# Deeper product ring and later Pool start for the ScalarE/Pool share of the 31-tap depthwise convolution

A Trainium2 kernel in raw Bass, reviewed for correctness before it was run.

## The reference

~~~python
import jax, jax.numpy as jnp
from jax import lax
import numpy as np
D_MODEL = 1024
BATCH = 1
SEQ = 512
DEPTH = 2
CHUNK = 128
A_GROUPS = 4
A_GROUP_DIM = 128
A_WIDTH = A_GROUPS * A_GROUP_DIM
DIL_WINDOWS = (128, 512, 2048)
DIL_RATES = (1, 4, 16)
N_DIL = 3
B_HEADS = 8
B_HEAD_DIM = 64
B_WIDTH = B_HEADS * B_HEAD_DIM
ROPE_DIM = B_HEAD_DIM // 4
ROPE_THETA = 500000.0
C_WIDTH = 512
C_KERNEL = 31
D_WIDTH = 512
D_KERNEL = 3
D_FF = -(-8 * D_MODEL // (3 * 256)) * 256
EPS = 1e-6
NEG_INF = -1e30
AB_IN = 2 * A_WIDTH + 3 * N_DIL * B_HEADS * B_HEAD_DIM
AB_OUT = A_WIDTH + B_WIDTH
CD_IN = 2 * C_WIDTH + 3 * D_WIDTH
CD_OUT = C_WIDTH + D_WIDTH
N_AB = (DEPTH + 1) // 2
N_CD = DEPTH // 2
kernel_name = 'hybrid_gmlp_dilattn_conformer_shortconv'
def rms_norm(x, g):
    xf = x.astype(jnp.float32)
    y = xf * lax.rsqrt(jnp.mean(xf * xf, axis=-1, keepdims=True) + EPS)
    return (y * g.astype(jnp.float32)).astype(x.dtype)
def layer_norm(x, g, b):
    xf = x.astype(jnp.float32)
    xc = xf - jnp.mean(xf, axis=-1, keepdims=True)
    y = xc * lax.rsqrt(jnp.mean(xc * xc, axis=-1, keepdims=True) + EPS)
    return (y * g.astype(jnp.float32) + b.astype(jnp.float32)).astype(x.dtype)
def apply_rope(x, pos):
    half = ROPE_DIM // 2
    inv_freq = ROPE_THETA ** (-jnp.arange(half, dtype=jnp.float32) * 2.0 / ROPE_DIM)
    ang = pos[:, None] * inv_freq[None, :]
    cos = jnp.cos(ang)[None, :, None, :]
    sin = jnp.sin(ang)[None, :, None, :]
    xf = x.astype(jnp.float32)
    x1 = xf[..., :half]
    x2 = xf[..., half:ROPE_DIM]
    out = jnp.concatenate([x1 * cos - x2 * sin, x1 * sin + x2 * cos, xf[..., ROPE_DIM:]], axis=-1)
    return out.astype(x.dtype)
def causal_depthwise_conv(x, w):
    k, c = w.shape
    return lax.conv_general_dilated(
        x, w.astype(x.dtype)[:, None, :], window_strides=(1,), padding=[(k - 1, 0)],
        dimension_numbers=('NWC', 'WIO', 'NWC'), feature_group_count=c)
def chunked_spatial_gating(u, v, w_s, b_s):
    bn, s, _ = u.shape
    nc = s // CHUNK
    vg = v.reshape(bn, nc, CHUNK, A_GROUPS, A_GROUP_DIM)
    causal = jnp.tril(jnp.ones((CHUNK, CHUNK), dtype=bool))
    w = jnp.where(causal[None], w_s, 0.0).astype(v.dtype)
    mixed = jnp.einsum('gts,bnsgc->bntgc', w, vg) + b_s.T.astype(v.dtype)[None, None, :, :, None]
    return u * mixed.reshape(bn, s, A_WIDTH)
def dilated_group_attention(q, k, v, rate, n_back):
    bn, s, h, dh = q.shape
    span = rate * n_back
    s_pad = -(-s // span) * span
    length = s_pad // rate
    nb = length // n_back
    def to_blocks(t):
        t = jnp.pad(t, ((0, 0), (0, s_pad - s), (0, 0), (0, 0)))
        t = t.reshape(bn, length, rate, h, dh).transpose(0, 2, 1, 3, 4)
        return t.reshape(bn, rate, nb, n_back, h, dh)
    def with_prev(t):
        prev = jnp.pad(t[:, :, :-1], ((0, 0), (0, 0), (1, 0), (0, 0), (0, 0), (0, 0)))
        return jnp.concatenate([prev, t], axis=3)
    qb = to_blocks(q)
    kk = with_prev(to_blocks(k))
    vv = with_prev(to_blocks(v))
    scores = jnp.einsum('brnqhd,brnkhd->brnhqk', qb.astype(jnp.float32),
                        kk.astype(jnp.float32)) * (dh ** -0.5)
    qi = jnp.arange(n_back)[:, None]
    kj = jnp.arange(2 * n_back)[None, :]
    dist = qi + n_back - kj
    band = (dist >= 0) & (dist <= n_back)
    exists = (jnp.arange(nb)[:, None, None] > 0) | (kj[None] >= n_back)
    mask = band[None] & exists
    scores = jnp.where(mask[None, None, :, None], scores, NEG_INF)
    lse = jax.nn.logsumexp(scores, axis=-1)
    probs = jnp.exp(scores - lse[..., None])
    out = jnp.einsum('brnhqk,brnkhd->brnqhd', probs, vv.astype(jnp.float32))
    out = out.reshape(bn, rate, length, h, dh).transpose(0, 2, 1, 3, 4).reshape(bn, s_pad, h, dh)[:, :s]
    lse = lse.transpose(0, 1, 2, 4, 3).reshape(bn, rate, length, h)
    lse = lse.transpose(0, 2, 1, 3).reshape(bn, s_pad, h)[:, :s]
    return out, lse
def mixer_ab(h, w_in, sgu_g, sgu_b, sgu_w, sgu_bias, q_g, k_g, w_out):
    bn, s, _ = h.shape
    proj = h @ w_in
    a = jax.nn.gelu(proj[..., :2 * A_WIDTH], approximate=False)
    u, v = a[..., :A_WIDTH], a[..., A_WIDTH:]
    a_out = chunked_spatial_gating(u, layer_norm(v, sgu_g, sgu_b), sgu_w, sgu_bias)
    qkv = proj[..., 2 * A_WIDTH:].reshape(bn, s, 3, N_DIL, B_HEADS, B_HEAD_DIM)
    pos = jnp.arange(s, dtype=jnp.float32)
    outs, lses = [], []
    for g in range(N_DIL):
        q = apply_rope(rms_norm(qkv[:, :, 0, g], q_g[g]), pos)
        k = apply_rope(rms_norm(qkv[:, :, 1, g], k_g[g]), pos)
        o, l = dilated_group_attention(q, k, qkv[:, :, 2, g], DIL_RATES[g], DIL_WINDOWS[g] // DIL_RATES[g])
        outs.append(o)
        lses.append(l)
    wts = jax.nn.softmax(jnp.stack(lses), axis=0)
    b_out = jnp.sum(wts[..., None] * jnp.stack(outs), axis=0).astype(h.dtype).reshape(bn, s, B_WIDTH)
    return jnp.concatenate([a_out, b_out], axis=-1) @ w_out
def mixer_cd(h, w_in, conv_c_w, conv_c_b, c_ln_g, c_ln_b, conv_d_w, w_out):
    proj = h @ w_in
    c = proj[..., :C_WIDTH] * jax.nn.sigmoid(proj[..., C_WIDTH:2 * C_WIDTH])
    c = causal_depthwise_conv(c, conv_c_w) + conv_c_b.astype(c.dtype)
    c = jax.nn.silu(layer_norm(c, c_ln_g, c_ln_b))
    gate_b, gate_c, hv = jnp.split(proj[..., 2 * C_WIDTH:], 3, axis=-1)
    d = gate_b * causal_depthwise_conv(gate_c * hv, conv_d_w)
    return jnp.concatenate([c, d], axis=-1) @ w_out
def swiglu(h, w_gate, w_up, w_down):
    return (jax.nn.silu(h @ w_gate) * (h @ w_up)) @ w_down
def setup_inputs(seed: int = 0) -> dict:
    key = jax.random.key(seed)
    ks = jax.random.split(key, 24)
    f32 = jnp.float32
    def nrm(k, shape, scale):
        return jax.random.normal(k, shape, f32) * scale
    def gain(k, shape):
        return 1.0 + 0.05 * jax.random.normal(k, shape, f32)
    return {
        'x': jax.random.normal(ks[0], (BATCH, SEQ, D_MODEL), f32),
        'ab_norm_g': gain(ks[1], (N_AB, D_MODEL)),
        'ab_w_in': nrm(ks[2], (N_AB, D_MODEL, AB_IN), D_MODEL ** -0.5),
        'sgu_norm_g': gain(ks[3], (N_AB, A_WIDTH)),
        'sgu_norm_b': nrm(ks[4], (N_AB, A_WIDTH), 0.02),
        'sgu_w': nrm(ks[5], (N_AB, A_GROUPS, CHUNK, CHUNK), 0.5 * CHUNK ** -0.5),
        'sgu_bias': gain(ks[6], (N_AB, A_GROUPS, CHUNK)),
        'q_norm_g': gain(ks[7], (N_AB, N_DIL, B_HEAD_DIM)),
        'k_norm_g': gain(ks[8], (N_AB, N_DIL, B_HEAD_DIM)),
        'ab_w_out': nrm(ks[9], (N_AB, AB_OUT, D_MODEL), AB_OUT ** -0.5),
        'cd_norm_g': gain(ks[10], (N_CD, D_MODEL)),
        'cd_w_in': nrm(ks[11], (N_CD, D_MODEL, CD_IN), D_MODEL ** -0.5),
        'conv_c_w': nrm(ks[12], (N_CD, C_KERNEL, C_WIDTH), C_KERNEL ** -0.5),
        'conv_c_b': nrm(ks[13], (N_CD, C_WIDTH), 0.02),
        'c_ln_g': gain(ks[14], (N_CD, C_WIDTH)),
        'c_ln_b': nrm(ks[15], (N_CD, C_WIDTH), 0.02),
        'conv_d_w': nrm(ks[16], (N_CD, D_KERNEL, D_WIDTH), D_KERNEL ** -0.5),
        'cd_w_out': nrm(ks[17], (N_CD, CD_OUT, D_MODEL), CD_OUT ** -0.5),
        'ffn_norm_g': gain(ks[18], (DEPTH, D_MODEL)),
        'ffn_w_gate': nrm(ks[19], (DEPTH, D_MODEL, D_FF), D_MODEL ** -0.5),
        'ffn_w_up': nrm(ks[20], (DEPTH, D_MODEL, D_FF), D_MODEL ** -0.5),
        'ffn_w_down': nrm(ks[21], (DEPTH, D_FF, D_MODEL), D_FF ** -0.5),
    }
def reference(x, ab_norm_g, ab_w_in, sgu_norm_g, sgu_norm_b, sgu_w, sgu_bias, q_norm_g, k_norm_g,
              ab_w_out, cd_norm_g, cd_w_in, conv_c_w, conv_c_b, c_ln_g, c_ln_b, conv_d_w, cd_w_out,
              ffn_norm_g, ffn_w_gate, ffn_w_up, ffn_w_down):
    for layer in range(DEPTH):
        i = layer // 2
        if layer % 2 == 0:
            h = rms_norm(x, ab_norm_g[i])
            x = x + mixer_ab(h, ab_w_in[i], sgu_norm_g[i], sgu_norm_b[i], sgu_w[i], sgu_bias[i],
                             q_norm_g[i], k_norm_g[i], ab_w_out[i])
        else:
            h = rms_norm(x, cd_norm_g[i])
            x = x + mixer_cd(h, cd_w_in[i], conv_c_w[i], conv_c_b[i], c_ln_g[i], c_ln_b[i],
                             conv_d_w[i], cd_w_out[i])
        h = rms_norm(x, ffn_norm_g[layer])
        x = x + swiglu(h, ffn_w_gate[layer], ffn_w_up[layer], ffn_w_down[layer])
    return x
_drawn_inputs = setup_inputs
def setup_inputs(seed=0):
    import zlib
    import numpy as np
    out = dict(_drawn_inputs(seed))
    spreads = {}
    factors = {'sgu_norm_g': 5.646,
     'sgu_norm_b': 26.966,
     'q_norm_g': 8.0,
     'k_norm_g': 8.0,
     'conv_c_b': 4.637,
     'c_ln_g': 3.362,
     'c_ln_b': 8.0,
     'sgu_bias': 3.072}
    for name, (base, spread) in spreads.items():
        noise = np.random.default_rng([zlib.crc32(name.encode()), seed]).standard_normal(out[name].shape)
        drawn = base * np.exp(spread * noise) if base else spread * noise
        out[name] = __import__('jax').numpy.asarray(drawn.astype(out[name].dtype))
    for name, factor in factors.items():
        out[name] = (out[name] * factor).astype(out[name].dtype)
    return out
~~~

## The kernel before

This version passed the check below.

Parts that the change does not touch are left out, as marked.

~~~python
from contextlib import ExitStack
import concourse.bass as bass
from concourse import mybir
F32 = mybir.dt.float32
F32R = mybir.dt.float32r
I32 = mybir.dt.int32
ALU = mybir.AluOpType
ACT = mybir.ActivationFunctionType
P = 128
T = 512
D = 1024
KD = D // P
FF = 2816
NF = FF // P
TB = T // P
HALF = NF // 2
PAIRS = 4
NB_SLOTS = 9
A_SLOTS = 8
AB_SLOTS = A_SLOTS + NB_SLOTS * PAIRS + NB_SLOTS
GU_SLOTS = 2 * NF
DN_SLOTS = 2 * KD
CD_SLOTS = 20
CDO_SLOTS = 8
C_TAPS = 31
D_TAPS = 3
KEYS = T + 2 * P
EPS = 1e-6
MAGIC = 1597463007.0
BIG = 3.0e38
S_PAIR = A_SLOTS
S_FFN0 = AB_SLOTS
S_DN0 = S_FFN0 + GU_SLOTS
S_CD = S_DN0 + DN_SLOTS
S_FFN1 = S_CD + CD_SLOTS + CDO_SLOTS
S_DN1 = S_FFN1 + GU_SLOTS
V_QK = 0
V_AB, V_F0, V_CD, V_F1 = 6, 14, 22, 30
V_CW = 38
V_CB = V_CW + 4 * C_TAPS
V_LG = V_CB + 4
V_LB = V_LG + 4
V_DW = V_LB + 4
V_SG = V_DW + 4 * D_TAPS
V_SB = V_SG + 4
V_N = V_SB + 4
C_ID = 0
C_HM = 128
C_1024 = 130
C_512 = 131
C_AVG = 132
C_ONES = C_AVG + 128
C_N = C_ONES + 128
MISC = 2
SC = 3
PT = 5
WSUM = 5
OB = 7
STAT, BC = 7, 6
def build(nc, x_cls, x_nat, w_ab, w_dn0, w_cd, w_dn1, vecs_d, consts_d, sgu_bias_d, sguw_d, masks_d, rope_d, out):
    with ExitStack() as ctx:
        def alloc(c, name, shape, dt=F32):
            return c.enter_context(nc.sbuf_tensor(name, shape, dt))
        def sem(name):
            return ctx.enter_context(nc.semaphore(name))
        xres = alloc(ctx, "xres", [P, KD, T])
        xg_hi = alloc(ctx, "xg_hi", [P, KD, T], F32R)
        xg_lo = alloc(ctx, "xg_lo", [P, KD, T], F32R)
        raw = alloc(ctx, "raw", [P, 4 * HALF * P])
        split = alloc(ctx, "split", [P, 48 * P], F32R)
        rstd_b = alloc(ctx, "rstd_b", [P, T])
        sq_acc = alloc(ctx, "sq_acc", [P, T])
        sq_buf = alloc(ctx, "sq_buf", [P, 2, T])
        tmp = alloc(ctx, "tmp", [P, 2, T])
        vecs = alloc(ctx, "vecs", [P, V_N])
        consts = alloc(ctx, "consts", [P, C_N])
        rstd_t = alloc(ctx, "rstd_t", [P, TB])
        rstd_t2 = alloc(ctx, "rstd_t2", [P, TB])
        st_m = alloc(ctx, "st_m", [P, 16])
        st_y = alloc(ctx, "st_y", [P, 16])
        st_t = alloc(ctx, "st_t", [P, 16])
        st_h = alloc(ctx, "st_h", [P, 16])
        nmax = alloc(ctx, "nmax", [P, 2])
        den = alloc(ctx, "den", [P, 2])
        rden = alloc(ctx, "rden", [P, 2])
        gate_cell = alloc(ctx, "gate_cell", [P, 1])
        ident = consts[:, C_ID:C_ID + P]
        with ExitStack() as ab:
            cat_hi = alloc(ab, "cat_hi", [P, KD, T], F32R)
            cat_lo = alloc(ab, "cat_lo", [P, KD, T], F32R)
            rope = alloc(ab, "rope", [P, 2, T])
            qk_next = alloc(ab, "qk_next", [P, 6, T])
            qk_cur = alloc(ab, "qk_cur", [P, 6, T])
            v_raw = alloc(ab, "v_raw", [P, 3, T])
            wide = alloc(ab, "wide", [P, 2 * T])
            with ExitStack() as a:
                vg = alloc(a, "vg", [P, 4, T])
                u = alloc(a, "u", [P, 4, T])
                sguw = alloc(a, "sguw", [P, 4, P])
                sgu_bias = alloc(a, "sgu_bias", [P, 4, P])
                gate_bias = alloc(a, "gate_bias", [P, 4, P])
                ln_scale = alloc(a, "ln_scale", [P, TB])
                ln_shift = alloc(a, "ln_shift", [P, TB])
                bn = alloc(a, "bn", [P, TB, 6])
                mv = alloc(a, "mv", [P, TB, 2])
            with ExitStack() as b:
                masks = alloc(b, "masks", [P, TB, KEYS])
                sm = alloc(b, "sm", [P, KEYS])
                prob = alloc(b, "prob", [P, KEYS])
                prob_t = alloc(b, "prob_t", [P, KEYS])
                v_cur = alloc(b, "v_cur", [P, 3, TB, P])
        with ExitStack() as ffn:
            h_hi = alloc(ffn, "h_hi", [P, NF, T], F32R)
            h_lo = alloc(ffn, "h_lo", [P, NF, T], F32R)
            g_act = alloc(ffn, "g_act", [P, 2, T])
        with ExitStack() as cd:
            ccat_hi = alloc(cd, "ccat_hi", [P, KD, T], F32R)
            ccat_lo = alloc(cd, "ccat_lo", [P, KD, T], F32R)
            c_in = alloc(cd, "c_in", [P, 4, T])
            c_acc = alloc(cd, "c_acc", [P, 4, T])
            c_gate = alloc(cd, "c_gate", [P, 2, T])
            c_sig = alloc(cd, "c_sig", [P, 2, T])
            d_y = alloc(cd, "d_y", [P, 2, T])
            d_z = alloc(cd, "d_z", [P, 2, T])
            d_out = alloc(cd, "d_out", [P, 2, T])
            prods = alloc(cd, "prods", [P, 3, T])
        ps = ctx.enter_context(nc.psum_tensor("ps", [P, 8, T], F32))
        scores = ps[:, SC:SC + 2, :].rearrange("p b t -> p (b t)")[:, 0:KEYS]
        probsT = ps[:, PT:PT + 2, :].rearrange("p b t -> p (b t)")[:, 0:KEYS]
        x_loaded = [sem(f"x_loaded_{k}") for k in range(KD)]
        vecs_loaded, xnat_loaded, const_loaded, a_loaded, rope_loaded, masks_loaded = (
            sem(n) for n in ("vecs_loaded", "xnat_loaded", "const_loaded", "a_loaded", "rope_loaded", "masks_loaded"))
        raw3 = [sem(f"raw3_{i}") for i in range(3)]
        raw4 = [sem(f"raw4_{i}") for i in range(4)]
        hi_ready, lo_ready, slot_done = sem("hi_ready"), sem("lo_ready"), sem("slot_done")
        dve = sem("dve")
        xh_ready, xg_ready, sq_ready, sq_used = sem("xh_ready"), sem("xg_ready"), sem("sq_ready"), sem("sq_used")
        stat_ready, rstd_tok, bc_ready, rstd_ready = (
            sem(n) for n in ("stat_ready", "rstd_tok", "bc_ready", "rstd_ready"))
        a_lin, gelu_done, sguw_masked, vt_ready, ln_ready, mix_ready, cat_f, cat_h, cat_l = (
            sem(n) for n in ("a_lin", "gelu_done", "sguw_masked", "vt_ready", "ln_ready", "mix_ready",
                             "cat_f", "cat_h", "cat_l"))
        qkv_used, qk_cur_ready = sem("qkv_used"), sem("qk_cur_ready")
        scores_ready, scores_used, exp_done, probs_ready, pt_ready, pt_out, pv_done = (
            sem(n) for n in ("scores_ready", "scores_used", "exp_done", "probs_ready", "pt_ready", "pt_out",
                             "pv_done"))
        misc_ready, misc_used, rq_ready = sem("misc_ready"), sem("misc_used"), sem("rq_ready")
        out_ready, out_used = sem("out_ready"), sem("out_used")
        up_used, lin_ready, silu_done, h_f, h_h, h_ready, dn_used = (
            sem(n) for n in ("up_used", "lin_ready", "silu_done", "h_f", "h_h", "h_ready", "dn_used"))
        cd_used, cgate_act, ccat_f, ccat_h, ccat_l, conv, mean_ready, xc_ready = (
            sem(n) for n in ("cd_used", "cgate_act", "ccat_f", "ccat_h", "ccat_l", "conv", "mean_ready", "xc_ready"))
        ln_factors, wsum_ready, sgu_bias_ready = sem("ln_factors"), sem("wsum_ready"), sem("sgu_bias_ready")
        c_ready, prod_ready, prod_added = sem("c_ready"), sem("prod_ready"), sem("prod_added")
        cn_ready, csilu_done, cdo_ready, stored = (
            sem(n) for n in ("cn_ready", "csilu_done", "cdo_ready", "stored"))
        def raw_ab(s):
            return raw[:, (s % 3) * KD * P:(s % 3 + 1) * KD * P]
        def raw_late(q, tiles):
            return raw[:, (q % 4) * HALF * P:((q % 4) * HALF + tiles) * P]
        def hi_lo_ab(s):
            o = (s % 3) * 16 * P
            return split[:, o:o + KD * P], split[:, o + KD * P:o + 2 * KD * P]
        def hi_lo_late(q, tiles):
            o = (q % 2) * 22 * P
            return split[:, o:o + tiles * P], split[:, o + tiles * P:o + 2 * tiles * P]
        def natural(ap):
            return ap.rearrange("p (i r) -> p r i", r=TB)
        def classes(ap):
            return ap.rearrange("p (r i) -> p r i", r=TB)
        block = ctx.enter_context(nc.Block())
        @block.sync
        def _(sp):
            def load(dst, src, s_):
                sp.dma_start(dst, src).then_inc(s_, 16)
            def slot(dram, index, dst, s_):
                load(dst, dram[index, :, :] if isinstance(index, int) else
                     dram[bass.ds(index, 1), :, :].rearrange("a p n -> p (a n)"), s_)
            slot(w_ab, 0, raw_ab(0), raw3[0])
            load(vecs[:], vecs_d, vecs_loaded)
            for k in range(KD):
                load(xres[:, k, :], x_cls[:, k, :], x_loaded[k])
                if k in (3, 7):
# ... lines 184 to 190 left out
                for b in range(3):
                    sp.wait_ge(lo_ready, 3 * i + (b - 2))
                    slot(w_ab, 3 * i + b, raw_ab(b), raw3[b])
            sp.wait_ge(xg_ready, KD)
            sp.wait_ge(sq_used, KD)
            load(xres[:], x_nat, xnat_loaded)
            sp.wait_ge(cat_l, 4)
            load(masks[:], masks_d, masks_loaded)
            with sp.Fori(6, 17) as i:
                for b in range(3):
                    sp.wait_ge(lo_ready, 3 * i + (b - 2))
                    slot(w_ab, 3 * i + b, raw_ab(b), raw3[b])
            for s in (51, 52):
                sp.wait_ge(lo_ready, s - 2)
                slot(w_ab, s, raw_ab(s), raw3[s % 3])
            def phase(dram, start, n, tiles, at, skip=0):
                with sp.Fori(skip, n // 4) as i:
                    for b in range(4):
                        sp.wait_ge(lo_ready, 4 * i + (start + b - 3))
                        slot(dram, 4 * i + (at + b), raw_late(b, tiles), raw4[b])
            sp.wait_ge(lo_ready, AB_SLOTS)
            for b in range(4):
                slot(w_ab, AB_SLOTS + b, raw_late(b, KD), raw4[b])
            phase(w_ab, S_FFN0, GU_SLOTS, KD, AB_SLOTS, skip=1)
            phase(w_dn0, S_DN0, DN_SLOTS, HALF, 0)
            phase(w_cd, S_CD, CD_SLOTS + CDO_SLOTS + GU_SLOTS, KD, 0)
            phase(w_dn1, S_DN1, DN_SLOTS, HALF, 0)
            with sp.Fori(0, KD) as n:
                sp.wait_ge(dn_used, n + (KD + 1))
                sp.dma_start(out[bass.ds(n, 1), :, :].rearrange("a p t -> p (a t)"),
                             xres[:, bass.ds(n, 1), :].rearrange("p a t -> p (a t)")).then_inc(stored, 16)
            sp.wait_ge(stored, 16 * KD)
        @block.gpsimd
        def _(pool):
            def lo_part(s, src, hi_lo):
                hi, lo = hi_lo
                pool.wait_ge(hi_ready, s + 1)
                pool.tensor_tensor(lo, src, hi.bitcast(F32), ALU.subtract).then_inc(lo_ready, 1)
            for s in range(3):
                lo_part(s, raw_ab(s), hi_lo_ab(s))
            pool.wait_ge(a_loaded, 32)
            pool.affine_select(out=sguw[:], in_=sguw[:], compare_op=ALU.is_ge, fill=0.0, base=0,
                               pattern=[[0, 4], [1, P]], channel_multiplier=-1).then_inc(sguw_masked, 1)
            with pool.Fori(1, 17) as i:
                for b in range(3):
                    lo_part(3 * i + b, raw_ab(b), hi_lo_ab(b))
            for s in (51, 52):
                lo_part(s, raw_ab(s), hi_lo_ab(s))
            def lo_phase(start, n, tiles):
                with pool.Fori(0, n // 4) as i:
                    for b in range(4):
                        lo_part(4 * i + (start + b), raw_late(b, tiles), hi_lo_late(b, tiles))
            lo_phase(S_FFN0, GU_SLOTS, KD)
            lo_phase(S_DN0, DN_SLOTS, HALF)
            d = 1
            for q in range(20):
                lo_part(S_CD + q, raw_late(q, KD), hi_lo_late(q, KD))
                for _ in range(2 if q >= 3 else 0):
                    if d < C_TAPS:
                        pool.wait_ge(prod_ready, d + 1)
                        if d > 1:
                            pool.wait_ge(prod_added, d - 1)
                        pool.tensor_tensor(c_acc[:, 0, d:T], c_acc[:, 0, d:T], prods[:, d % 3, 0:T - d], ALU.add)\
                            .then_inc(prod_added, 1)
                        d += 1
            assert d == C_TAPS
            lo_phase(S_CD + 20, CDO_SLOTS + GU_SLOTS, KD)
            lo_phase(S_DN1, DN_SLOTS, HALF)
        @block.scalar
        def _(act):
            def hi_late(s, q, tiles, fills):
                act.wait_ge(raw4[q % 4], fills)
                act.wait_ge(slot_done, s - 1)
                act.activation(hi_lo_late(q, tiles)[0], raw_late(q, tiles), ACT.Copy).then_inc(hi_ready, 1)
            def x_hi(k, col):
                gain = vecs[:, col + k:col + k + 1]
                act.activation(xg_hi[:, k, :], xres[:, k, :], ACT.Identity, scale=gain).then_inc(xh_ready, 1)
            def x_square(k, h, m):
                if m >= 2:
                    act.wait_ge(sq_used, m - 1)
                act.activation(sq_buf[:, h, :], xres[:, k, :], ACT.Square).then_inc(sq_ready, 1)
            def first_hi(s):
                act.wait_ge(raw3[s], 16)
                act.activation(hi_lo_ab(s)[0], raw_ab(s), ACT.Copy).then_inc(hi_ready, 1)
            first_hi(0)
            act.wait_ge(vecs_loaded, 16)
            for k in range(KD):
                act.wait_ge(x_loaded[k], 16)
                x_hi(k, V_AB)
                if k == 4:
                    first_hi(1)
            for k in range(KD):
                x_square(k, k % 2, k)
            def gelu(j):
                act.wait_ge(a_lin, j + 1)
                dst = vg[:, j, :] if j < 4 else u[:, j - 4, :]
                act.activation(natural(dst), classes(tmp[:, j % 2, :]), ACT.Gelu).then_inc(gelu_done, 1)
            for j in range(A_SLOTS):
                s = j + 2
                act.wait_ge(raw3[s % 3], 16 * (s // 3 + 1))
                if s >= 3:
                    act.wait_ge(slot_done, s - 2)
                act.activation(hi_lo_ab(s)[0], raw_ab(s), ACT.Copy).then_inc(hi_ready, 1)
                if j >= 2:
                    gelu(j - 2)
            gelu(A_SLOTS - 2)
            def attention_softmax(j, n):
                act.wait_ge(scores_used, n + 1)
                act.activation(prob[:], sm[:], ACT.Exp, bias=nmax[:, j % 2:j % 2 + 1], scale=-1.0,
                               accum_out=den[:, j % 2:j % 2 + 1]).then_inc(exp_done, 1)
            def probs_out(j, n):
                act.wait_ge(pt_ready, n + 1)
                if j:
                    act.wait_ge(pv_done, n)
                act.activation(prob_t[:], probsT, ACT.Copy).then_inc(pt_out, 1)
            def concat_hi(index, f_count, src):
                act.wait_ge(cat_f, f_count)
                act.activation(cat_hi[:, index, :] if isinstance(index, int) else
                               cat_hi[:, bass.ds(index, 1), :].rearrange("p a t -> p (a t)"),
                               src, ACT.Copy).then_inc(cat_h, 1)
            def pair_stage(st, attn, proj=True):
                for j in range(NB_SLOTS):
# ... lines 313 to 324 left out
                    if not attn and j == 2:
                        for c in range(TB):
                            act.wait_ge(ln_factors, 2)
                            act.activation(vg[:, c, :], ps[:, SC + c, :], ACT.Identity, scale=ln_scale[:, c:c + 1],
                                           bias=ln_shift[:, c:c + 1]).then_inc(ln_ready, 1)
                    if not attn:
# ... lines 331 to 357 left out
            for k in range(KD):
                act.wait_ge(out_used, KD + k + 1)
                x_hi(k, V_F0)
            hi_late(S_FFN0 + 1, 1, KD, 16)
            for k in range(KD):
                x_square(k, k % 2, KD + k)
            def gate_up(s0, q0, f0, next_tiles):
                hi_late(s0 + 2, 2, KD, 16 * (q0 // 4 + 1))
                def body(i, last, first=False):
                    for h in range(2):
                        f = 2 * i + (f0 + h)
                        for e in range(2):
                            b = 2 * h + e + 3
                            tiles = next_tiles if last and b >= 4 else KD
                            hi_late(4 * i + (s0 + b), b % 4, tiles, 16 * (i + (q0 // 4 + b // 4 + 1)))
                            if e == (1 if first and h == 0 else 0):
                                act.wait_ge(lin_ready, f + 1)
                                act.activation(g_act[:, 0, :], tmp[:, 0, :], ACT.Silu).then_inc(silu_done, 1)
                                act.wait_ge(h_f, f + 1)
                                dst = h_hi[:, f - f0, :] if isinstance(i, int) else \
                                    h_hi[:, bass.ds(2 * i + h, 1), :].rearrange("p a t -> p (a t)")
                                act.activation(dst, g_act[:, 1, :], ACT.Copy).then_inc(h_h, 1)
                n = GU_SLOTS // 4
                body(0, False, first=True)
                with act.Fori(1, n - 1) as i:
                    body(i, False)
                body(n - 1, True)
            def down(s1, q1, col=None, m0=0):
                def body(i, last):
                    for b in range(3, 7):
                        tiles = HALF if b == 3 or not last else KD
                        if b == 3 or not last or col is not None:
                            hi_late(4 * i + (s1 + b), b % 4, tiles, 16 * (i + (q1 // 4 + b // 4 + 1)))
                        if col is not None and b in (3, 5):
                            n = 2 * i + (b - 3) // 2
                            act.wait_ge(dn_used, n + 1)
                            x_hi(n, col)
                            x_square(n, (b - 3) // 2, n + m0)
                        if last and b == 5:
                            break
                for i in range(DN_SLOTS // 4):
                    body(i, i == DN_SLOTS // 4 - 1)
            gate_up(S_FFN0, 0, 0, HALF)
            down(S_DN0, GU_SLOTS, V_CD, 2 * KD)
            q_cd = GU_SLOTS + DN_SLOTS
            n_cat = 0
            products = [0]
            def pool_tap():
                d = products[0]
                if d == C_TAPS:
                    return
                w = V_CW + C_TAPS - 1 - d
                if d == 0:
                    act.wait_ge(c_ready, 1)
                    act.activation(c_acc[:, 0, :], c_in[:, 0, :], ACT.Identity, scale=vecs[:, w:w + 1],
                                   bias=vecs[:, V_CB:V_CB + 1]).then_inc(prod_ready, 1)
                else:
                    if d > 3:
                        act.wait_ge(prod_added, d - 3)
                    act.activation(prods[:, d % 3, :], c_in[:, 0, :], ACT.Identity, scale=vecs[:, w:w + 1])\
                        .then_inc(prod_ready, 1)
                products[0] += 1
            for q in range(CD_SLOTS + CDO_SLOTS):
                hi_late(S_CD + q + 2, (q + 2) % 4, KD, 16 * ((q_cd + q + 2) // 4 + 1))
                if 2 <= q <= 8 and q % 2 == 0:
                    i = q // 2 - 1
                    act.wait_ge(cd_used, 2 * i + 2)
                    act.activation(c_sig[:, i % 2, :], c_gate[:, i % 2, :], ACT.Sigmoid).then_inc(cgate_act, 1)
                if 2 <= q < 18:
                    for _ in range(2):
                        pool_tap()
                if q >= 24:
                    for k in (2 * (q - 24), 2 * (q - 24) + 1):
                        act.wait_ge(cd_used, 28 + k + 1)
                        x_hi(k, V_F1)
                        x_square(k, k % 2, 3 * KD + 4 + k)
                if 8 <= q < 20 and (q - 8) % 3 == 2:
                    act.wait_ge(ccat_f, n_cat + 1)
                    act.activation(ccat_hi[:, 4 + n_cat, :], d_out[:, n_cat % 2, :], ACT.Copy).then_inc(ccat_h, 1)
                    n_cat += 1
                if q == 21:
                    for i in range(4):
                        act.wait_ge(xc_ready, i + 1)
                        act.wait_ge(sq_used, 3 * KD + i - 1)
                        act.activation(sq_buf[:, i % 2, :], c_acc[:, i, :], ACT.Square).then_inc(sq_ready, 1)
                if q == 22:
                    for i in range(4):
                        act.wait_ge(cn_ready, i + 1)
                        act.activation(c_in[:, i, :], c_acc[:, i, :], ACT.Silu, scale=vecs[:, V_LG + i:V_LG + i + 1],
                                       bias=vecs[:, V_LB + i:V_LB + i + 1]).then_inc(csilu_done, 1)
                        act.wait_ge(csilu_done, i + 1)
                        act.activation(ccat_hi[:, i, :], c_in[:, i, :], ACT.Copy).then_inc(ccat_h, 1)
            q_f1 = q_cd + CD_SLOTS + CDO_SLOTS
            gate_up(S_FFN1, q_f1, NF, HALF)
            down(S_DN1, q_f1 + GU_SLOTS)
        @block.tensor
        def _(pe):
            def passes(out_, hi, lo, t, m_hi, m_lo, first, last):
                w_hi, w_lo = hi[:, t * P:(t + 1) * P], lo[:, t * P:(t + 1) * P]
                pe.matmul(out_, w_hi, m_hi, start=first, stop=False)
                pe.matmul(out_, w_hi, m_lo, start=False, stop=False)
                return pe.matmul(out_, w_lo, m_hi, start=False, stop=last)
            def project(s, hi_lo, bank, act_hi, act_lo, kts=range(KD), ready=None):
                pe.wait_ge(lo_ready, s + 1)
                for t, k in enumerate(kts):
                    if ready is not None:
                        pe.wait_ge(ready[0], ready[1] + k + 1)
                    last = passes(ps[:, bank, :], *hi_lo, t, act_hi[:, k, :], act_lo[:, k, :], t == 0,
                                  t == len(kts) - 1)
                last.then_inc(slot_done, 1)
            def norm_sums(which, mean_col):
                pe.wait_ge(sq_used, (8, 16, 24, 28, 36)[which - 1])
                for r in range(TB):
                    last = pe.matmul(ps[:, STAT, r:r + 1], sq_acc[:, r * P:(r + 1) * P],
                                     consts[:, mean_col:mean_col + 1], start=True, stop=True)
                last.then_inc(stat_ready, 1)
            def norm_spread(which):
# ... lines 475 to 683 left out
            def channel_mean():
                pe.wait_ge(conv, 3 * C_TAPS)
                pe.wait_ge(prod_added, C_TAPS - 1)
                for i in range(4):
                    last = pe.matmul(ps[:, BC, :], consts[:, C_AVG:C_AVG + P], c_acc[:, i, :], start=(i == 0),
                                     stop=(i == 3))
                last.then_inc(mean_ready, 1)
# ... lines 691 to 704 left out
        def _(v):
# ... lines 706 to 713 left out
            def rsqrt(n):
                m, y, t, h = (z[:, 0:n] for z in (st_m, st_y, st_t, st_h))
                link(v.tensor_scalar(t.bitcast(I32), m.bitcast(I32), 1, None, ALU.logical_shift_right), fence=False)
                link(v.tensor_scalar(h, m, -0.5, None, ALU.mult))
                link(v.tensor_scalar(y.bitcast(I32), t.bitcast(I32), -1.0, MAGIC, ALU.mult, ALU.add))
                for _ in range(3):
                    link(v.tensor_tensor(t, y, y, ALU.mult))
                    link(v.tensor_tensor(t, t, h, ALU.mult))
                    link(v.scalar_tensor_tensor(out=y, in0=t, scalar=1.5, in1=y, op0=ALU.add, op1=ALU.mult))
            def x_lo(k, col, count):
                gain = vecs[:, col + k:col + k + 1]
                v.wait_ge(xh_ready, count)
                v.scalar_tensor_tensor(out=xg_lo[:, k, :], in0=xres[:, k, :], scalar=gain,
                                       in1=xg_hi[:, k, :].bitcast(F32), op0=ALU.mult, op1=ALU.subtract)\
                    .then_inc(xg_ready, 1)
            def norm_finish(which, spread=True):
                v.wait_ge(stat_ready, which)
                link(v.tensor_scalar(st_m[:, 0:TB], ps[:, STAT, 0:TB], EPS, None, ALU.add))
                rsqrt(TB)
                v.tensor_copy(rstd_t[:], st_y[:, 0:TB]).then_inc(rstd_tok, 1)
# ... lines 734 to 738 left out
            def add_square(h, m, restart=False):
# ... lines 740 to 742 left out
                else:
                    v.wait_ge(sq_used, m)
                    v.tensor_tensor(sq_acc[:], sq_acc[:], sq_buf[:, h, :], ALU.add).then_inc(sq_used, 1)
            def scaled(dst, bank):
                return v.tensor_tensor(dst, ps[:, bank, :], rstd_b[:], ALU.mult)
# ... lines 748 to 761 left out
            for g in range(4):
                v.scalar_tensor_tensor(out=gate_bias[:, g, :], in0=ps[:, WSUM, g * P:(g + 1) * P],
                                       scalar=vecs[:, V_SB + g:V_SB + g + 1], in1=sgu_bias[:, g, :],
                                       op0=ALU.mult, op1=ALU.add).then_inc(sgu_bias_ready, 1)
            v.wait_ge(sgu_bias_ready, 4)
            def scores_to_softmax(j, n):
                v.wait_ge(masks_loaded, 16)
                v.wait_ge(scores_ready, n + 1)
                gate()
                v.tensor_tensor_reduce(out=sm[:], in0=scores, in1=masks[:, j % TB, :], scale=-0.125, scalar=BIG,
                                       op0=ALU.add, op1=ALU.min, accum_out=nmax[:, j % 2:j % 2 + 1])\
                    .then_inc(scores_used, 1)
            def normalise(j, n):
# ... lines 775 to 781 left out
            def head_factors(b, k):
# ... lines 783 to 785 left out
                for t in range(2):
# ... lines 787 to 789 left out
                    link(ins, fence=(t == 1))
                ins = v.tensor_scalar(st_m[:, 0:16], st_m[:, 0:16], EPS, None, ALU.add)
                ins.then_inc(misc_used, 1)
                v.wait_ge(misc_used, k + 1)
# ... lines 794 to 800 left out
            def head_scale(b, t, k):
                tile_ = 2 * b + t
                v.wait_ge(misc_ready, k + 1)
                v.scalar_tensor_tensor(out=qk_next[:, tile_, :], in0=qk_next[:, tile_, :],
                                       scalar=vecs[:, V_QK + tile_:V_QK + tile_ + 1], in1=ps[:, MISC, :],
                                       op0=ALU.mult, op1=ALU.mult).then_inc(misc_used, 1)
                v.wait_ge(misc_used, k + 1)
            half_turn = [i + 8 if i < 8 else i - 8 if i < 16 else i for i in range(32)]
            def rotate(b):
# ... lines 810 to 815 left out
                link(v.tensor_tensor(tmp[:], tmp[:], rope[:, 1:2, :].to_broadcast([P, 2, T]), ALU.mult))
                link(v.tensor_tensor(both, both, tmp[:], ALU.add))
            def attention_out(st):
                v.wait_ge(pv_done, 8 * st)
# ... lines 820 to 828 left out
            def pair_stage(st, attn, proj=True):
                base = misc_base(st, attn)
                nv = 3 if attn else 0
                for j in range(NB_SLOTS):
# ... lines 833 to 860 left out
                    if not proj and j < 8:
                        v.wait_ge(slot_done, S_PAIR + 9 * st + j + 1)
                        if j == 0:
                            v.wait_ge(xnat_loaded, 16)
                        v.tensor_tensor(xres[:, j, :], xres[:, j, :], ps[:, j % 2, :], ALU.add).then_inc(out_used, 1)
                if proj:
                    for b in range(3):
# ... lines 868 to 871 left out
            def gmlp_norm():
# ... lines 873 to 876 left out
                for c in range(TB):
                    link(v.bn_aggr(mv[:, c, :], bn[:, c, :]), fence=(c == TB - 1))
                link(v.tensor_scalar(st_m[:, 0:TB], mv[:, :, 1], EPS, None, ALU.add))
                rsqrt(TB)
                v.tensor_copy(ln_scale[:], st_y[:, 0:TB]).then_inc(ln_factors, 1)
                v.scalar_tensor_tensor(out=ln_shift[:], in0=mv[:, :, 0], scalar=-1.0, in1=st_y[:, 0:TB],
                                       op0=ALU.mult, op1=ALU.mult).then_inc(ln_factors, 1)
            def gmlp_gate(g):
# ... lines 885 to 888 left out
                link(v.scalar_tensor_tensor(out=dst.rearrange("p (c t) -> p c t", c=TB),
                                            in0=ps[:, SC + g, :].rearrange("p (c t) -> p c t", c=TB),
                                            scalar=vecs[:, V_SG + g:V_SG + g + 1], in1=bias, op0=ALU.mult,
                                            op1=ALU.add))
                v.tensor_tensor(dst, dst, u[:, g, :], ALU.mult).then_inc(cat_f, 1)
            def gmlp_lo(g):
# ... lines 895 to 907 left out
            for n in range(KD):
                v.wait_ge(*((out_ready, n + 1) if n < KD - 1 else (slot_done, AB_SLOTS)))
                v.tensor_tensor(xres[:, n, :], xres[:, n, :], ps[:, n % 3, :], ALU.add).then_inc(out_used, 1)
                if n >= 1:
                    x_lo(n - 1, V_F0, KD + n)
# ... lines 913 to 929 left out
            def down(s1, n0, col=None, m0=0):
                for n in range(KD):
                    v.wait_ge(slot_done, s1 + 2 * n + 2)
                    v.tensor_tensor(xres[:, n, :], xres[:, n, :], ps[:, 4 + n % 2, :], ALU.add).then_inc(dn_used, 1)
                    if col is not None:
                        x_lo(n, col, m0 + n + 1)
# ... lines 936 to 941 left out
            def conv_steps(count, ready):
                while count:
# ... lines 944 to 949 left out
                    if d == 0:
                        ins = v.tensor_scalar(c_acc[:, i, :], c_in[:, i, :], vecs[:, w:w + 1],
                                              vecs[:, V_CB + i:V_CB + i + 1], ALU.mult, ALU.add)
                    else:
                        v.wait_ge(conv, steps[i][-1])
                        ins = v.scalar_tensor_tensor(out=c_acc[:, i, d:T], in0=c_in[:, i, 0:T - d],
                                                     scalar=vecs[:, w:w + 1], in1=c_acc[:, i, d:T], op0=ALU.mult,
                                                     op1=ALU.add)
                    ins.then_inc(conv, 1)
                    steps[i].append(sum(map(len, steps.values())) + 1)
                    count -= 1
            for i in range(4):
# ... lines 962 to 967 left out
                v.wait_ge(cgate_act, i + 1)
                v.tensor_tensor(c_in[:, i, :], tmp[:, i % 2, :], c_sig[:, i % 2, :], ALU.mult).then_inc(c_ready, 1)
                v.wait_ge(c_ready, i + 1)
                conv_steps(CONV_EARLY if i >= 1 else 0, i + 1)
            for i in range(4):
# ... lines 973 to 981 left out
                w = V_DW + i * D_TAPS
                link(v.tensor_scalar(z, y, vecs[:, w + 2:w + 3], None, ALU.mult))
                for d in (1, 2):
                    link(v.scalar_tensor_tensor(out=z[:, d:T], in0=y[:, 0:T - d], scalar=vecs[:, w + 2 - d:w + 3 - d],
                                                in1=z[:, d:T], op0=ALU.mult, op1=ALU.add))
                conv_steps(CONV_STEP, 4)
                v.wait_ge(slot_done, S_CD + b + 3)
# ... lines 989 to 996 left out
            def add_out(m):
                nonlocal e
                for n in range(2):
# ... lines 1000 to 1003 left out
                    t = 2 * (m % 4) + n
                    v.tensor_tensor(xres[:, t, :], xres[:, t, :], ps[:, e % 6, :], ALU.add).then_inc(cd_used, 1)
                    e += 1
            conv_steps(3 * C_TAPS, 4)
# ... lines 1008 to 1010 left out
            for i in range(4):
                v.tensor_tensor(c_acc[:, i, :], c_acc[:, i, :], ps[:, BC, :], ALU.subtract).then_inc(xc_ready, 1)
            for i in range(4):
                add_square(i % 2, 3 * KD + i, restart=(i == 0))
# ... lines 1015 to 1018 left out
            for i in range(4):
                v.tensor_tensor(c_acc[:, i, :], c_acc[:, i, :], ps[:, BC, :], ALU.mult).then_inc(cn_ready, 1)
            for i in range(4):
                v.wait_ge(ccat_h, 4 + i + 1)
                v.tensor_tensor(ccat_lo[:, i, :], c_in[:, i, :], ccat_hi[:, i, :].bitcast(F32), ALU.subtract)\
                    .then_inc(ccat_l, 1)
            for m in range(4, 8):
# ... lines 1026 to 1034 left out
LOOP_STEPS = 8 * 2 + 3 * (2 + 12 + 5)
GATED_AT = {4: (0,), 5: (1, 2), 6: (3,)}
CONV_EARLY = 10
CONV_STEP = 6
# ... lines 1039 to 1045 left out
def kernel(**inputs):
# ... lines 1047 to 1095 left out
    def taps(w):
        return w.T.reshape(4, 128, w.shape[0]).transpose(1, 0, 2).reshape(128, -1)
    vecs = np.concatenate(qk + [cols(a["ab_norm_g"][0]), cols(a["ffn_norm_g"][0]), cols(a["cd_norm_g"][0]),
                                cols(a["ffn_norm_g"][1]), taps(a["conv_c_w"][0]), cols(a["conv_c_b"][0]),
                                cols(a["c_ln_g"][0]), cols(a["c_ln_b"][0]), taps(a["conv_d_w"][0]),
# ... lines 1101 to 1129 left out
    arrays = {"x_cls": x_cls, "x_nat": x_nat, "w_ab": w_ab, "w_dn0": down(0), "w_cd": w_cd, "w_dn1": down(1),
              "vecs_d": vecs, "consts_d": consts, "sgu_bias_d": sgu_bias, "sguw_d": sguw, "masks_d": masks, "rope_d": rope}
    nc = _bacc.Bacc("TRN2", target_bir_lowering=False, num_devices=1)
    args = []
    for name in arrays:
        arrays[name] = np.ascontiguousarray(arrays[name])
        args.append(nc.dram_tensor(name, arrays[name].shape, _mybir.dt.float32, kind="ExternalInput").ap())
    out = nc.dram_tensor("out", [KD, 128, T], _mybir.dt.float32, kind="ExternalOutput").ap()
# ... lines 1138 to 1142 left out
~~~

## The change

Channel block 0 of the 31-tap convolution is split between ScalarE, which writes each shifted-tap product into `prods`, and Pool, which adds the products into `c_acc[:, 0, :]`. The change widens that ring from 3 to `PRODS = 8` tiles, so that ScalarE can run further ahead of Pool. Pool begins its additions two weight slots later, at `q >= 5`, still two per slot, so that products are normally waiting when it reaches them.

~~~diff
--- before.py
+++ after.py
@@ -23,8 +23,9 @@
 CD_SLOTS = 20
 CDO_SLOTS = 8
 C_TAPS = 31
 D_TAPS = 3
+PRODS = 8
 KEYS = T + 2 * P
 EPS = 1e-6
 MAGIC = 1597463007.0
 BIG = 3.0e38
@@ -122,9 +123,9 @@
             c_sig = alloc(cd, "c_sig", [P, 2, T])
             d_y = alloc(cd, "d_y", [P, 2, T])
             d_z = alloc(cd, "d_z", [P, 2, T])
             d_out = alloc(cd, "d_out", [P, 2, T])
-            prods = alloc(cd, "prods", [P, 3, T])
+            prods = alloc(cd, "prods", [P, PRODS, T])
         ps = ctx.enter_context(nc.psum_tensor("ps", [P, 8, T], F32))
         scores = ps[:, SC:SC + 2, :].rearrange("p b t -> p (b t)")[:, 0:KEYS]
         probsT = ps[:, PT:PT + 2, :].rearrange("p b t -> p (b t)")[:, 0:KEYS]
         x_loaded = [sem(f"x_loaded_{k}") for k in range(KD)]
@@ -244,14 +245,14 @@
             lo_phase(S_DN0, DN_SLOTS, HALF)
             d = 1
             for q in range(20):
                 lo_part(S_CD + q, raw_late(q, KD), hi_lo_late(q, KD))
-                for _ in range(2 if q >= 3 else 0):
+                for _ in range(2 if q >= 5 else 0):
                     if d < C_TAPS:
                         pool.wait_ge(prod_ready, d + 1)
                         if d > 1:
                             pool.wait_ge(prod_added, d - 1)
-                        pool.tensor_tensor(c_acc[:, 0, d:T], c_acc[:, 0, d:T], prods[:, d % 3, 0:T - d], ALU.add)\
+                        pool.tensor_tensor(c_acc[:, 0, d:T], c_acc[:, 0, d:T], prods[:, d % PRODS, 0:T - d], ALU.add)\
                             .then_inc(prod_added, 1)
                         d += 1
             assert d == C_TAPS
             lo_phase(S_CD + 20, CDO_SLOTS + GU_SLOTS, KD)
@@ -411,11 +412,11 @@
                     act.wait_ge(c_ready, 1)
                     act.activation(c_acc[:, 0, :], c_in[:, 0, :], ACT.Identity, scale=vecs[:, w:w + 1],
                                    bias=vecs[:, V_CB:V_CB + 1]).then_inc(prod_ready, 1)
                 else:
-                    if d > 3:
-                        act.wait_ge(prod_added, d - 3)
-                    act.activation(prods[:, d % 3, :], c_in[:, 0, :], ACT.Identity, scale=vecs[:, w:w + 1])\
+                    if d > PRODS:
+                        act.wait_ge(prod_added, d - PRODS)
+                    act.activation(prods[:, d % PRODS, :], c_in[:, 0, :], ACT.Identity, scale=vecs[:, w:w + 1])\
                         .then_inc(prod_ready, 1)
                 products[0] += 1
             for q in range(CD_SLOTS + CDO_SLOTS):
                 hi_late(S_CD + q + 2, (q + 2) % 4, KD, 16 * ((q_cd + q + 2) // 4 + 1))
~~~

## The check

The check is the build for the chip, then a run in the instruction-level simulator with its race detector on. The run must end, and the outputs must be finite and agree with the reference within bounds. The ways it can end:

A. it passes
B. a data race: two accesses to the same memory (SBUF, PSUM or DRAM) that nothing orders, a PSUM bank conflict among them
C. a semaphore race: a wait that different increments can meet, or an increment or clear that is not ordered with a wait and can change what the wait sees
D. deadlock or hang: instructions wait on each other for ever, whether the build finds the cycle, the simulator stops, or the run times out
E. NaN or inf turns up in an output or on the way
F. wrong values: finite, but they differ from the reference by more than the check allows
G. a read of memory that was never written or still holds another tile's data, or an access out of bounds
H. the build refuses the kernel: no space, an operand or instruction that the hardware rules do not allow, or a check of the builder such as low-precision accumulation
I. the chip stops the program with an error

## The review, before the run

**Tap counts.** Pool runs `for _ in range(2 if q >= 5 else 0)` for q = 5..19. That is 15 slots of 2, or 30 additions, and d goes from 1 to exactly 31. `assert d == C_TAPS` therefore holds with no slack. ScalarE taps over `2 <= q < 18`, 32 calls for 31 taps, and the extra call returns early. `prod_added` ends at 30, which is what `pe.wait_ge(prod_added, C_TAPS - 1)` asks for. `prod_ready` ends at 31, and Pool's last wait is `d + 1` = 31.

**Ring reuse.** Product d lies in tile d % 8. Taps 1..7 use tiles 1..7 and tap 8 uses tile 0, which is new because tap 0 goes straight to `c_acc`. Tap 9 returns to tile 1 and waits for `prod_added >= 1`, which is Pool's read of tap 1. In general `act.wait_ge(prod_added, d - PRODS)` covers the read of tap d-8, the tile's last user. Writer, reader and guard all use `PRODS`; no modulus of 3 remains in the shown code.

**Pool's read-modify-write of `c_acc`.** `pool.wait_ge(prod_added, d - 1)` still orders each addition after the previous one. Tap 1's `prod_ready >= 2` covers ScalarE's initial write of `c_acc`. Both semaphores have one incrementing engine, in order.

**Deadlock.** This place deserves the least trust, because Pool also makes the weights' low parts.
- At slot q ScalarE emits taps up to 2q-3 and so needs `prod_added >= 2q-11`. Pool supplies that with its first tap at slot q-1. At q = 6, tap 9 needs 1, which is Pool's first tap at slot 5.
- Pool at slot q adds up to tap 2q-8, which ScalarE emitted at slot q-2, just after the `hi_late` that Pool's `lo_part` at q already needs.
- ScalarE's `hi_late(S_CD + q + 2)` needs PE to have finished slot q, hence Pool's `lo_part` at q. That sits behind Pool's taps of slot q-1, which need only ScalarE's slot q-3.
- Every edge points backwards in time, so no cycle forms.

**The later finish.** Pool now ends at slot 19 instead of 17. PE's `channel_mean` also waits for `conv` = 93. VectorE reaches that only in the last block of its D loop, after it has waited for projection slots through 18. `channel_mean` cannot precede slot 19 in PE, so the last two Pool slots cannot be trapped behind it.

**Space and overlays.** `prods` grows from 6 to 16 KiB per partition. The permanent tensors take about 109 KiB and the `cd` group now 84 KiB, about 193 KiB in all. The feed-forward group needs 92 KiB and the attention group about 97, so the peak does not move. `prods` is allocated last in its group, so no other tensor shifts.

It covers group offsets 68–84 KiB, all inside `h_lo` (44–88 KiB): tiles 12..19 instead of 12..14.
- Before: PE's reads of those tiles in the first down projection precede ScalarE's first product, because `hi_late` at q = 2 waits for `slot_done >= S_CD + 3`. Older attention tensors there were already overwritten by `h_lo`, so the same chain covers them.
- After: Pool's last read reaches PE by `prod_added`. VectorE consumes PE's mean from `ps[:, BC, :]` before it goes on to the second feed-forward. `g_act` starts at 88 KiB and is untouched.

**Uninitialised reads.** Each activation writes a full T-wide tile, and Pool reads `0:T - d` of it after `prod_ready`.

**Numerics.** The products and their order of addition are the same as before, so the values do not change. The causal shift is untouched.

**Operands.** Dtypes, partitions and engines are unchanged, and Pool still touches only SBUF.

What remains is the unseen part of the PE and VectorE programs, which the change does not edit.

A 95%, B 2%, C 0.5%, D 1.5%, E 0.2%, F 0.3%, G 0.2%, H 0.2%, I 0.1%.

Forecast: A

## The result

The version passed the check.

## Which parts matter

Each of these was run through the same check:

- the change without its part at lines 126 to 126 (from `prods = alloc(cd, "prods", [P, 3, T])`) of the kernel before: was refused by the build ("IndexError: index 3 for dimension 1 is out of range [0, 3) for [128, 3, 512]. Note bass does not support negative indexing. /   line 1139, in kernel: build(nc, *args, out) /   line 224, in build: @block.gpsimd")
- the change without its part at lines 415 to 417 (from `if d > 3:`) of the kernel before: read memory that it had not written, or went out of bounds ("RuntimeError: Attempt to read data for sbuf tensor prods (id: 60) accessed memory that's potentially conflicting with /   - h_lo (line 64, ")

## Why

**Ring indices on both sides.** After the change ScalarE writes `prods[:, d % PRODS, :]` and Pool reads `prods[:, d % PRODS, 0:T - d]`, so tap d is read from the tile it was written to. The runs settle that the allocation and ScalarE's index must move with Pool's index.

- With the allocation left at 3 tiles, the build stops with an IndexError on index 3, reported at `@block.gpsimd`. Pool starts at `d = 1`, and tap 3 is the first whose index, 3, lies outside 0..2.
- With ScalarE left at `d % 3` and Pool at `d % PRODS`, the run stops on a read of `prods` that conflicts with `h_lo`. ScalarE then puts tap 3 in tile 0 and fills only tiles 0..2, while Pool looks for it in tile 3. The message does not print the tap; this is counted from the code.

**The overlay.** `prods` sits at group offsets 68–84 KiB and `h_lo` at 44–88 KiB, so a tile that ScalarE never writes still holds feed-forward data. The second run confirms that overlap. In the full change, `pool.wait_ge(prod_ready, d + 1)` puts each Pool read after ScalarE has written the whole tile.

**Reuse of a tile.** The previous user of tap d's tile is tap d-8, and `act.wait_ge(prod_added, d - PRODS)` waits for Pool's read of it. A second chain gives the same order. At slot q, ScalarE's `hi_late` for `S_CD + q + 2` waits for PE to finish slot q, which needs Pool's `lo_part` of slot q. In Pool's queue that follows tap 2q-10, which itself waited for `prod_added` of 2q-11. ScalarE's last tap at slot q, 2q-3, needs just that value. A missing guard might therefore go unnoticed at this ring size (not run).

**Pool's in-place sum.** `pool.wait_ge(prod_added, d - 1)` orders each addition after the one before. The first needs `prod_ready` of 2, so ScalarE's initial write of `c_acc` has landed.

**Counts.** Slots 5..19 give 15 × 2 = 30 additions, so d ends at 31 and `assert d == C_TAPS` holds exactly. A start at `q >= 6` would give 28 additions, and the assert would stop the build (not run). PE's wait for `C_TAPS - 1` is met by the last addition.

**No cycle.** In code order Pool runs `lo_part` of slot q, then its additions. Those reach tap 2q-8, which ScalarE issues at slot q-2, after the `hi_late` that the same `lo_part` already waited for and, at its even slots up to 8, a wait on `cd_used` before the Sigmoid. ScalarE's reuse guard at slot q needs at most Pool's first addition of slot q-1, and its `hi_late` needs, through PE, Pool's `lo_part` of slot q. Neither engine waits for a later step of the other.

**Late finish.** Pool now ends at slot 19. `channel_mean` also waits for `pe.wait_ge(conv, 3 * C_TAPS)`, which VectorE completes only after its work on the projection slots through 18. The passing run agrees that nothing is trapped behind it.

**Values.** The products and their order of addition are unchanged.

**Not settled.** No run leaves out the later start or the Pool-side index alone, and none removes the reuse guard. The order against the second feed-forward's `h_lo` writes runs partly through lines not printed; only the pass with the race detector speaks for it. Nothing shown says whether the kernel got faster.

## On a chip

The pass says nothing of speed: the Trainium skill's page "SBUF — State Buffer" says that GpSimd shares an SBUF port pair with VectorE under an exclusive lock, so Pool's two-input additions and VectorE's own convolution steps may hold each other up. Whether the later start helps on a chip rests on nothing shown.

## The review in hindsight

The forecast was right. The deciding step was the deadlock count: ScalarE's need of `prod_added >= 2q-11` set against Pool's first addition of slot q-1, and Pool's tap 2q-8 against ScalarE's slot q-2. Beside it stands the check that writer, reader and guard all use `PRODS`; its phrase "no modulus of 3 remains in the shown code" holds for `prods` only, since `raw_ab` still uses `s % 3`. Both runs with a part left out fail where the allocation or the ScalarE side no longer agrees with Pool's index.

The overlay account, which placed `prods` inside `h_lo`, named the very tensor that the second run reports. The review treated `act.wait_ge(prod_added, d - PRODS)` as the cover for reuse and did not notice that the weight-slot chain already implies it at this size. That is an omission rather than an error.

## What to carry to other kernels

When a ring changes size, check the allocation, the writer's index and guard, and the reader's index as one set. Here, leaving out the first was refused by the build, and leaving the writer side on the old modulus made the reader touch a tile that was never filled. Where tensors share bytes by scope, an unfilled tile can hold another tensor's data, so compute the offsets. When a consumer starts later, recount its trips against the total and trace each wait back to a step already issued.
